# A change to a kernel

A Trainium2 kernel in raw Bass. Each change is traced through the code before it is run; then its result is given, and at the end why.

## The inputs

From the reference program:

~~~python
D_MODEL = 1024
BATCH = 1
SEQ = 512
DEPTH = 1
POOL_WINDOWS = (2, 4, 8, 16)
POOL_GROUPS = len(POOL_WINDOWS)
POOL_GROUP_W = 128
POOL_W = POOL_GROUPS * POOL_GROUP_W
N_HEADS = 8
HEAD_DIM = 64
N_KV_GROUPS = 2
HEADS_PER_GROUP = N_HEADS // N_KV_GROUPS
ATTN_W = N_HEADS * HEAD_DIM
KV_W = N_KV_GROUPS * HEAD_DIM
N_KV_SLOTS = 6
N_NSA_BRANCHES = 3
CMP_BLOCK = 32
CMP_STRIDE = 16
CMP_HIDDEN = 128
SEL_BLOCK = 64
N_SELECT = 16
WINDOW = 512
QUERY_CHUNK = 16
ROPE_THETA = 500000.0
ROT_DIM = HEAD_DIM // 4
N_MERGE = 2
D_FF = 2816
CONV_WIDTH = 3
IN_W = POOL_W + ATTN_W + N_KV_SLOTS * KV_W + N_HEADS * N_NSA_BRANCHES + N_MERGE * D_MODEL
RMS_EPS = 1e-6
NEG_INF = -1e30
SEL_FORCE = 1e9
DEPTH_2 = 2
CHUNK = 64
Q_BLOCK = 128
EPS = 1e-6
GLA_HEADS = 4
GLA_DK = 64
GLA_DV = 128
GLA_RANK = 16
GLA_TAU = 16.0
DSA_HEADS = 4
DSA_HD = 128
IDX_HEADS = 8
IDX_HD = 64
TOPK_MAX = 256
DIFF_HEADS = 4
DIFF_HD = 64
BR_W = 512
N_BRANCH = 3
N_IN = int(sum(SIZES))
F32 = jnp.float32
def setup_inputs(seed=0):
    out = dict(first_inputs(seed))
    for name, value in second_inputs(seed + 1).items():
        if name != "x":
            out[name + "_2"] = value
    return out
def setup_inputs(seed=0):
    import zlib
    import numpy as np
    out = dict(_drawn_inputs(seed))
    spreads = {}
    factors = {'q_norm_g': 8.0,
     'k_norm_g': 8.0,
     'conv_b': 8.0,
     'norm_g_2': 2.858,
     'gla_ba_2': 2.958,
     'gla_norm_g_2': 7.579,
     'dsa_qn_g_2': 8.0,
     'dsa_kn_g_2': 8.0,
     'diff_qn_g_2': 8.0,
     'diff_kn_g_2': 8.0,
     'diff_lq1_2': 3.294,
     'diff_lk1_2': 8.0,
     'diff_lk2_2': 8.0}
    for name, (base, spread) in spreads.items():
        noise = np.random.default_rng([zlib.crc32(name.encode()), seed]).standard_normal(out[name].shape)
        drawn = base * np.exp(spread * noise) if base else spread * noise
        out[name] = jnp.asarray(drawn.astype(out[name].dtype))
    for name, factor in factors.items():
        out[name] = (out[name] * factor).astype(out[name].dtype)
    return out
~~~

## The kernel

This version passes the check below. Parts that the changes do not touch are left out, as marked.

~~~python
from contextlib import ExitStack
import numpy as np
import concourse.bass as bass
from concourse import mybir
F32 = mybir.dt.float32
F32R = mybir.dt.float32r
BF16 = mybir.dt.bfloat16
I32 = mybir.dt.int32
ALU = mybir.AluOpType
ACT = mybir.ActivationFunctionType
AX = mybir.AxisListType
P = 128
S = 512
D = 1024
KT = D // P
# ... lines 16 to 18 left out
ROT = 16
THETA = 500000.0
N_CMP = 31
CMP_STRIDE = 16
# ... lines 23 to 27 left out
CH = 64
# ... lines 29 to 37 left out
V_PE = 128
V_GLA, V_DQ, V_DK, V_CQ, V_CK = 192, 194, 196, 198, 200
V_LAM = 202
NVEC = 210
C_ID, C_BLK, C_ONE, C_PERM, C_SUF = 0, 128, 256, 384, 512
C_IND = 640
C_CNT = 642
C_INVF, C_SGN, C_VALID, C_EPS, C_ONES1 = 706, 707, 708, 709, 710
# ... lines 46 to 48 left out
NCST = 769
M_ID, M_TRI, M_CH, M_CMP = 0, 128, 256, 384
NMSK = 512
# ... lines 52 to 67 left out
    at, c, t = {}, 0, 0
    for name, n, per in sections:
        at[name] = (c, n, t, per)
# ... lines 71 to 77 left out
def section(name, l=None):
    if l is None:
        return POS1[name]
    c, n, t, per = POS2[name]
    return CHUNKS1 + CHUNKS2 * l + c, n, TILES1 + TILES2 * l + t, per
def two_block_kernel(nc, x_in, pos_in, w_in, vec_in, cst_in, msk_in, cmpw_in, small_in, spread_in, out):
    with ExitStack() as ctx:
        def sb(name, shape, dt):
            return ctx.enter_context(nc.sbuf_tensor(name, shape, dt))
        def sem(name):
            return ctx.enter_context(nc.semaphore(name))
# ... lines 89 to 92 left out
        vec, cst, msk = sb("vec", [P, NVEC], F32), sb("cst", [P, NCST], F32), sb("msk", [P, NMSK], BF16)
        stat = sb("stat", [P, 64], F32)
        work = sb("work", [P, 15360], F32)
        split = sb("split", [P, 11328], F32R)
        pp = [ctx.enter_context(nc.psum_tensor(f"pp{i}", [P, S], F32)) for i in range(2)]
        ps = [ctx.enter_context(nc.psum_tensor(f"ps{i}", [P, S], F32)) for i in range(2)]
        pt = [ctx.enter_context(nc.psum_tensor(f"pt{i}", [P, S], F32)) for i in range(2)]
        po = [ctx.enter_context(nc.psum_tensor(f"po{i}", [P, S], F32)) for i in range(2)]
        def wv(at, *dims):
            n = int(np.prod(dims))
            v = work[:, at:at + n]
            if len(dims) == 2:
                v = v.rearrange("p (a b) -> p a b", a=dims[0])
            elif len(dims) == 3:
                v = v.rearrange("p (a b c) -> p a b c", a=dims[0], b=dims[1])
            return v
# ... lines 109 to 118 left out
        def con(c, n=1):
            return cst[:, c:c + n]
        ident, blk, ones, perm, suf = (con(c, P) for c in (C_ID, C_BLK, C_ONE, C_PERM, C_SUF))
        idb = msk[:, M_ID:M_ID + P]
        raw_in = [sem(f"raw_in{i}") for i in range(2)]
        w_hi, w_lo = sem("w_hi"), sem("w_lo")
        mm_done = sem("mm_done")
        evac = sem("evac")
        const_in = sem("const_in")
        stage = {e: sem(f"stage_{e}") for e in ("pe", "act", "dve", "pool")}
        sq_ready, ss_done, root_ready = sem("sq_ready"), sem("ss_done"), sem("root_ready")
        nrm_ready, nrm_hi = sem("nrm_ready"), sem("nrm_hi")
        h_even, h_odd = sem("h_even"), sem("h_odd")
        hn_sq, hn_ss, hn_root, hn_out = sem("hn_sq"), sem("hn_ss"), sem("hn_root"), sem("hn_out")
        hn_inv, hn_bc, spread_in_sb = sem("hn_inv"), sem("hn_bc"), sem("spread_in_sb")
        hn_perm, hn_rope = sem("hn_perm"), sem("hn_rope")
# ... lines 135 to 141 stand in the diff
        o_out, ring_in, v_in = sem("o_out"), sem("ring_in"), sem("v_in")
        cs_ready, cs_sub, cs_exp, cs_p = sem("cs_ready"), sem("cs_sub"), sem("cs_exp"), sem("cs_p")
        ct_done, ct_out = sem("ct_done"), sem("ct_out")
        pool_in, pool_mm, poolw_in = sem("pool_in"), sem("pool_mm"), sem("poolw_in")
        part_hi = sem("part_hi")
        ff_conv, ff_sig, ff_prod, ff_hi = sem("ff_conv"), sem("ff_sig"), sem("ff_prod"), sem("ff_hi")
        ff_lo = sem("ff_lo")
        ix_done, ix_relu = sem("ix_done"), sem("ix_relu")
        y_ready, y_lo, m_lo = sem("y_ready"), sem("y_lo"), sem("m_lo")
        lam_in, lam_sum, lam_exp = sem("lam_in"), sem("lam_sum"), sem("lam_exp")
        o_done, pool_out = sem("o_done"), sem("pool_out")
        wa2_in, z_done, g_exp, g_la = sem("wa2_in"), sem("z_done"), sem("g_exp"), sem("g_la")
        suf_done, decayed, kdec_ready = sem("suf_done"), sem("decayed"), sem("kdec_ready")
        u_done, state_ready, gla_o = sem("u_done"), sem("state_ready"), sem("gla_o")
        out_done = sem("out_done")
        stage_no = {e: 0 for e in stage}
        block = ctx.enter_context(nc.Block())
        def stage_end(eng, me):
            eng.drain().then_inc(stage[me], 1)
            stage_no[me] += 1
            for other in stage:
                if other != me:
                    eng.wait_ge(stage[other], stage_no[me])
# ... lines 165 to 212 left out
        def pe_tm(pe, name, l, cols, at=0, stride=256, tile0=0, chunk_waits=True):
            c0, n, t0, per = section(name, l)
            par0, slot0 = par_of(name, l)
            for k in range(n):
                slot = (slot0 + k) % 2
                if chunk_waits:
                    pe.wait_ge(w_lo, c0 + k + 1)
                wh, wl = weights(slot, KT, stride)
                for i in range(QT):
                    def product(bank):
                        for x in range(KT):
                            tt = slice(i * P, i * P + P)
                            last = three(bank[:, 0:cols], (hhi[:, x, tt], hlo[:, x, tt]),
                                         (wh[:, x, at:at + cols], wl[:, x, at:at + cols]), x == 0, x == KT - 1)
                        return last
                    pe_tile(pe, t0 + k * per + tile0 + i, (par0 + k * per + tile0 + i) % 2, product)
# ... lines 229 to 231 left out
        def act_tiles(act, name, l, evacuate):
            c0, n, t0, per = section(name, l)
            par0, slot0 = par_of(name, l)
            def body(j):
                for k in range(min(2, n)):
                    for m in range(per):
                        t = t0 + (2 * j + k) * per + m
                        act.wait_ge(mm_done, t + 1)
                        evacuate(pp[(par0 + k * per + m) % 2], (2 * j + k) * per + m, m).then_inc(evac, 1)
                    act_next(act, name, l, c0 + 2 * j + k, (slot0 + k) % 2)
            pairs(act, max(1, n // 2), body, peel=is_last(name, l))
# ... lines 243 to 247 left out
        def dve_next(dve, name, l, after=None):
            c0, n, t0, per = section(name, l)
            _, slot0 = par_of(name, l)
            def body(j):
                for k in range(min(2, n)):
                    if not is_last(name, l) or c0 + 2 * j + k + 2 < CHUNKS:
                        dve_conv(dve, c0 + 2 * j + k + 2, (slot0 + k) % 2)
                    if after is not None:
                        for m in range(per):
                            after((2 * j + k) * per + m, t0 + (2 * j + k) * per + m)
            pairs(dve, max(1, n // 2), body, peel=is_last(name, l))
        T_SQ, T_ROOT, T_RR, T_T = 0, 1024, 1536, 2048
        def act_norm(act, n):
# ... lines 261 to 265 left out
            nc.scalar.activation(wv(T_ROOT, 512), ps[0][:, :], ACT.Sqrt, scale=1.0 / D,
                                 bias=con(C_EPS)).then_inc(root_ready, 1)
            for k in range(KT):
                act.wait_ge(nrm_ready, KT * n + k + 1)
                nc.scalar.activation(hhi[:, k, :], wv(T_T + 512 * k, 512), ACT.Copy).then_inc(nrm_hi, 1)
# ... lines 271 to 284 left out
        def dve_norm(dve, n, gain):
            dve.wait_ge(root_ready, n + 1)
            inverse_root(dve, wv(T_RR, 512), wv(T_ROOT, 512), ps[0][:, :], D)
            for k in range(KT + 2):
                if k < KT:
                    nc.vector.scalar_tensor_tensor(out=wv(T_T + 512 * k, 512), in0=xT[:, k, :], scalar=gain(k),
                                                   in1=wv(T_RR, 512), op0=ALU.mult, op1=ALU.mult).then_inc(nrm_ready, 1)
# ... lines 292 to 296 left out
        def pool_norm(pool, n):
            for k in range(0, KT, 2):
                pool.wait_ge(nrm_hi, KT * n + k + 1)
                nc.gpsimd.tensor_tensor(hlo[:, k, :], wv(T_T + 512 * k, 512), hhi[:, k, :].bitcast(F32),
# ... lines 301 to 324 stand in the diff
                    _, width, _, dim, _, spread = items[s]
# ... lines 326 to 334 stand in the diff
                                     stop=True).then_inc(hn_bc, 1)
                if s >= 1:
                    src, width, _, _, tables, _ = items[s - 1]
                    if tables is not None:
                        pe.wait_ge(hn_out, base + s)
                        if r >= 2:
# ... lines 341 to 357 stand in the diff
                dve.drain()
            for s, (src, width, gain, _, tables, _) in enumerate(items):
                dve.wait_ge(hn_bc, base + s + 1)
# ... lines 361 to 378 stand in the diff
        prod_f = wv(4096, KT, S)
        gp_f, vl_f, dn_f = wv(0, KT, S), wv(4096, KT, S), wv(8192, KT, S)
# ... lines 381 to 391 left out
        c_f = wv(8192, 4, S)
# ... lines 393 to 409 left out
        P1, P_DSA, P_DIFF = 12800, 10240, 10240
# ... lines 411 to 413 left out
        def pe_scores(pe, u, i, q, k, rows, mask):
# ... lines 415 to 417 left out
            bank = ps[i % 2]
            three(bank[:, 0:w], [x[rows, i * P:i * P + P] for x in q], [x[rows, 0:w] for x in k], True, False)
            at, mk = mask(i)
# ... lines 421 to 430 left out
        def pe_transpose(pe, v, kb, exps, diags):
# ... lines 432 to 435 left out
            for i in range(kb, QT):
                for n, (src, diag) in enumerate(zip(exps, diags)):
                    last = nc.tensor.matmul(pt[kb % 2][:, (i - kb) * P:(i - kb + 1) * P],
# ... lines 439 to 489 left out
        def pe_branch(pe, name, l, operand, ready):
            c0, n, t0, per = section(name, l)
            par0, slot0 = par_of(name, l)
            for k in range(n):
# ... lines 494 to 496 left out
                for m in range(4):
                    def product(bank):
                        for x in range(4):
# ... lines 500 to 502 left out
                            last = three(bank[:, :], (wh[:, x, cc], wl[:, x, cc]), (y[0][:, x, :], y[1][:, x, :]),
# ... lines 504 to 509 left out
        def y_rows(g):
            return slice(64 * g, 64 * g + 64)
# ... lines 512 to 517 left out
        HN_LAYER = 8 + 8 + 4 + 4
# ... lines 519 to 526 left out
        def layer_items(l):
            dsa = [(a_f[:, t, :], S, col(V_DQ + l), P, None, C_ID) for t in range(4)]
            dsa += [(b_f[:, t, :], S, col(V_DK + l), P, None, C_S128) for t in range(4)]
            diff = [(a_f[:, t, :], S, col(V_CQ + l), 64, None, C_ID) for t in range(4)]
            diff += [(b_f[:, t, :], S, col(V_CK + l), 64, None, None) for t in range(4)]
            diff_o = [(a_f[:, t, :], S, con(C_1ML + l), P, None, C_ID) for t in range(4)]
            gla_o_ = [(a_f[:, t, :], S, col(V_GLA + l), P, None, C_ID) for t in range(4)]
            return dsa, diff, diff_o, gla_o_
        def y_parts(pe, n):
            return lambda k, x: pe.wait_ge(y_lo, 8 + 4 * n + x + 1)
        def pe_layer(pe, l):
            dsa, diff, diff_out, gla_out = layer_items(l)
            hb = HN1 + HN_LAYER * l
# ... lines 540 to 545 stand in the diff
            wh, wl = weights(slot0, KT, 256)
            def ik_product(bank):
                for x in range(KT):
                    last = three(bank[:, :], (wh[:, x, 0:P], wl[:, x, 0:P]), (hhi[:, x, :], hlo[:, x, :]), x == 0, x == KT - 1)
# ... lines 550 to 558 stand in the diff
                    e = 24 * l + 8 * (i - 1) + hd
                    if e >= 2:
                        pe.wait_ge(ix_relu, e - 1)
                    rows = y_rows(hd % 2)
                    three(ps[e % 2][:, 0:P * (i + 1)], [x[rows, hd // 2, i * P:i * P + P] for x in iqr],
                          [x[rows, 0:P * (i + 1)] for x in ikr], True, True).then_inc(ix_done, 1)
            stage_end(pe, "pe")
            for s in range(4 + 2):
                if s < 4:
                    pe.wait_ge(ring_in, 4 + 8 * l + s + 1)
                for i in range(QT + 1):
# ... lines 570 to 573 left out
                    if s >= 2 and i < QT:
# ... lines 575 to 578 left out
                        pe_pv(pe, U1 + 8 * l + s - 2, i, vr[s % 2], po[s % 2], i == 0, i == 3)
            stage_end(pe, "pe")
            pe_fm(pe, "bz", l, h, KT, 256)
            pe_fm(pe, "bgate", l, h, KT, 256)
# ... lines 583 to 593 stand in the diff
                    pe.wait_ge(ring_in, 4 + 8 * l + 4 + s + 1)
                for comp in range(2):
                    for i in range(QT):
                        if s < 4:
                            pe_scores(pe, U1 + 12 * l + 4 + 2 * s + comp, i, qr[s % 2], kr[s % 2], y_rows(comp), chunked)
# ... lines 599 to 620 left out
            for i in range(QT):
                last = nc.tensor.matmul(ps[i // 2][:, 256 * (i % 2):256 * (i % 2) + 256], alr_f[0:17, i * P:i * P + P],
# ... lines 623 to 627 left out
            for hp in range(2):
                for i in range(QT):
                    last = nc.tensor.matmul(pp[0][:, 8 * hp + 2 * i:8 * hp + 2 * i + 2], la_f[:, i, hp * P:hp * P + P],
                                            con(C_IND, 2), start=True, stop=True)
            last.then_inc(suf_done, 1)
            pe.wait_ge(kdec_ready, l + 1)
            for c in range(8 + 1):
                if c < 8:
                    i, rows = c // 2, y_rows(c % 2)
                    if c >= 1:
                        pe.wait_ge(state_ready, 8 * l + c)
                    for hp in range(2):
                        last = nc.tensor.matmul(pp[1][:, 256 * hp:256 * hp + 256], kd_f[rows, i, hp * P:hp * P + P],
                                                gv_f[rows, i, 256 * hp:256 * hp + 256], start=True, stop=True)
                    last.then_inc(u_done, 1)
                if c >= 1:
                    pe.wait_ge(state_ready, 8 * l + c)
                    for hd in range(4):
                        rows = y_rows(hd % 2)
                        bank = (po[0], po[1], ps[0], ps[1])[hd]
                        last = nc.tensor.matmul(bank[:, CH * (c - 1):CH * c],
                                                st_f[(c - 1) % 2][rows, hd // 2, P * (hd % 2):P * (hd % 2) + P],
                                                gq_f[rows, hd // 2, CH * (c - 1):CH * c], start=True, stop=True)
                    last.then_inc(gla_o, 1)
            stage_end(pe, "pe")
            pe_hn(pe, hb + 20, 4 + 4 * l, 0, gla_out, 6144, 6144 + 1536)
# ... lines 654 to 659 left out
        def act_layer(act, l):
            dsa, diff, diff_out, gla_out = layer_items(l)
# ... lines 662 to 678 stand in the diff
                    e = 24 * l + 8 * (i - 1) + hd
                    act.wait_ge(ix_done, e + 1)
                    if e - 24 * l >= 2:
                        act.wait_ge(post, POST_IX(l) + e - 24 * l - 1)
                    nc.scalar.activation(relu_f[e % 2][:, 0:P * (i + 1)], ps[e % 2][:, 0:P * (i + 1)], ACT.Relu,
                                         scale=0.125).then_inc(ix_relu, 1)
            stage_end(act, "act")
            for s in range(4 + 2):
# ... lines 687 to 697 left out
                if 2 <= s < 6:
                    act.wait_ge(pv_done, U1 + 8 * l + s - 2 + 1)
                    nc.scalar.activation(a_f[:, s - 2, :], po[s % 2][:, :], ACT.Copy).then_inc(o_out, 1)
            stage_end(act, "act")
            act_tiles(act, "bz", l, copy_to(z_f, ACT.Silu))
            act_tiles(act, "bgate", l, copy_to(gate_f, ACT.Sigmoid))
            act_y(act, 3 * l)
# ... lines 705 to 717 stand in the diff
                    for i in range(QT):
                        if s < 4:
# ... lines 720 to 722 left out
                            act_exp(act, u, i, wv(P_DIFF + TRI * (2 * (s % 2) + comp), TRI))
# ... lines 724 to 728 left out
                if 2 <= s < 6:
                    act.wait_ge(pv_done, U1 + 8 * l + 4 + s - 2 + 1)
                    nc.scalar.activation(a_f[:, s - 2, :], po[s % 2][:, :], ACT.Copy).then_inc(o_out, 1)
# ... lines 732 to 774 left out
        def act_y(act, n):
            for x in range(4):
                act.wait_ge(y_ready, 4 * n + x + 1)
                nc.scalar.activation(yr[0][:, x, :], a_f[:, x, :], ACT.Copy).then_inc(part_hi, 1)
# ... lines 779 to 790 left out
        def dve_branch(dve, name, l, b):
            c0, n, t0, per = section(name, l)
            _, slot0 = par_of(name, l)
# ... lines 794 to 798 left out
        def dve_y(dve, z_name, gate_name, l):
            c0, n, t0, per = section(z_name, l)
            def after(nn, t):
                dve.wait_ge(evac, t + 1)
                nc.vector.tensor_tensor(tile(a_f, nn), tile(a_f, nn), tile(z_f, nn), ALU.mult).then_inc(y_ready, 1)
            dve_next(dve, z_name, l, after)
            dve_next(dve, gate_name, l)
        def dve_layer(dve, l):
# ... lines 807 to 817 stand in the diff
                sc, m8 = sc_f[i % 2][:, 0:w], stat[:, 48:56]
                for hd in range(8):
# ... lines 820 to 822 left out
                    if hd == 0:
                        nc.vector.tensor_scalar(sc, r, iw_f[:, i, hd:hd + 1], None, ALU.mult).then_inc(post, 1)
                    else:
                        dve.drain()
                        nc.vector.scalar_tensor_tensor(out=sc, in0=r, scalar=iw_f[:, i, hd:hd + 1], in1=sc,
                                                       op0=ALU.mult, op1=ALU.add).then_inc(post, 1)
# ... lines 829 to 854 left out
                        dve.wait_ge(tr_done, 4 * v)
                    make_diag(diag_dsa, rcp[0]).then_inc(diag_ready, 1)
# ... lines 857 to 865 stand in the diff
            dve.drain().then_inc(lam_in, 1)
            dve.wait_ge(lam_exp, l + 1)
# ... lines 868 to 874 stand in the diff
                    for i in range(QT):
                        if s < 4:
# ... lines 877 to 913 left out
            nc.vector.tensor_scalar(la_f, la_f, 1.0 / 16, None, ALU.mult).then_inc(g_la, 1)
            dve.wait_ge(decayed, l + 1)
            nc.vector.tensor_tensor(kd_f, gk_f, za_f, ALU.mult).then_inc(kdec_ready, 1)
            for c in range(8):
# ... lines 918 to 920 left out
                for hp in range(2):
# ... lines 922 to 924 left out
                    else:
                        nc.vector.scalar_tensor_tensor(out=new, in0=st_f[(c - 1) % 2][:, hp, :], scalar=dec_f[:, hp, c:c + 1],
                                                       in1=pp[1][:, 256 * hp:256 * hp + 256], op0=ALU.mult, op1=ALU.add)
                dve.drain().then_inc(state_ready, 1)
            stage_end(dve, "dve")
            dve_hn(dve, hb + 20, 4 + 4 * l, 0, gla_out, 6144 + 1024, 6144 + 1536, 6144 + 2048)
# ... lines 931 to 933 left out
            dve_next(dve, "wout2", l, lambda n, t: dve_add_x(dve, prod_f, n, t))
            stage_end(dve, "dve")
# ... lines 936 to 942 stand in the diff
                nc.gpsimd.tensor_tensor(lo, src, hi.bitcast(F32), ALU.subtract)
            stage_end(pool, "pool")
# ... lines 945 to 949 left out
            def v_ring(s, v):
                if s >= 2:
                    pool.wait_ge(pv_done, v - 1)
                split_pool(pool, vr[s % 2], c_f[:, :, s * P:s * P + P]).then_inc(v_in, 1)
# ... lines 954 to 957 left out
            for s in range(4):
                if s < 2:
                    pool.wait_ge(ex_done, 4 * (U1 + 12 * l + s + 1))
                    ring(s + 2)
                else:
# ... lines 963 to 969 stand in the diff
            v_ring(0, 0)
            v_ring(1, 0)
# ... lines 972 to 988 left out
        def act_ff(act, r, k):
# ... lines 990 to 993 left out
            nc.scalar.activation(mr[0][:, k, :], gp_f[:, k, :], ACT.Copy).then_inc(ff_hi, 1)
        @block.tensor
        def _(pe):
# ... lines 997 to 999 left out
            pe_fm(pe, "u", None, h, KT, 256, h_ready(pe, 0))
            pe_fm(pe, "q", None, h, KT, 256)
# ... lines 1002 to 1029 stand in the diff
            stage_end(pe, "pe")
            for s in range(U1 + 2):
                if s < U1:
                    hd, b = s // 2, s % 2
                    t, g = hd // 2, hd % 2
                    if b == 0:
# ... lines 1036 to 1039 left out
                        rows = y_rows(g)
                        for i in range(QT):
                            three(pp[0][:, 32 * i:32 * i + 32], [x[rows, i * P:i * P + P] for x in qr[t % 2]],
                                  [x[rows, :] for x in kcr], True, False)
                            last = nc.tensor.matmul(pp[0][:, 32 * i:32 * i + 32], idb,
                                                    msk[:, M_CMP + 32 * i:M_CMP + 32 * i + 32],
                                                    start=False, stop=True)
                        last.then_inc(cs_ready, 1)
                for i in range(QT + 1):
# ... lines 1049 to 1052 left out
                    if s >= 2 and i < QT:
# ... lines 1054 to 1058 left out
                        if v % 2 == 1 and i == 3:
                            pe.wait_ge(ct_out, hv + 1)
                            last = nc.tensor.matmul(po[hv % 2][:, :], vc_f[0:32, :], ct_f[0:32, :],
                                                    start=False, stop=True)
                            last.then_inc(o_done, 1)
                if s < U1 and s % 2 == 1:
# ... lines 1065 to 1068 left out
                    for i in range(QT):
                        last = nc.tensor.transpose(pp[1][0:32, i * P:i * P + P], cp_f[:, i, :], ident)
# ... lines 1071 to 1095 left out
        def _(act):
# ... lines 1097 to 1100 left out
            nc.scalar.activation(sin_t, wv(T + 1024, S), ACT.Sin).then_inc(rope_sin, 1)
            nc.scalar.activation(cos_t, wv(T + 1536, S), ACT.Sin)
# ... lines 1103 to 1134 stand in the diff
            stage_end(act, "act")
            for s in range(U1 + 2):
# ... lines 1137 to 1150 left out
                if s < U1 and s % 2 == 1:
# ... lines 1152 to 1155 left out
                    nc.scalar.activation(ct_f[0:32, :], pp[1][0:32, :], ACT.Copy).then_inc(ct_out, 1)
                if s >= 3 and s % 2 == 1:
# ... lines 1158 to 1160 left out
                    nc.scalar.activation(q_f[y_rows(g), t, :], po[hv % 2][y_rows(g), :], ACT.Copy).then_inc(o_out, 1)
# ... lines 1162 to 1195 left out
        def _(dve):
# ... lines 1197 to 1217 left out
            nc.vector.tensor_scalar(kk, redc, float(np.pi), -TWO_PI, ALU.is_gt, ALU.mult)
            dve.drain()
            nc.vector.tensor_tensor(redc, redc, kk, ALU.add)
# ... lines 1221 to 1223 left out
            nc.vector.tensor_scalar(sin_t, sin_t, con(C_SGN), None, ALU.mult)
            nc.vector.memset(kc_f, 0.0)
# ... lines 1226 to 1241 stand in the diff
            stage_end(dve, "dve")
            for s in range(U1 + 2):
# ... lines 1244 to 1287 left out
            for g, w in enumerate(WINDOWS):
                src = u_f[:, g, :]
                cur, span, bufs = src, 1, [pa, pb]
# ... lines 1291 to 1316 left out
            for r in range(3):
                c0, n, t0, per = section(f"up{r}")
                for k in range(ROUNDS[r]):
# ... lines 1320 to 1322 left out
                    dve.wait_ge(evac, t0 + 2 * k + 1)
# ... lines 1324 to 1331 left out
                    nc.vector.tensor_scalar(y, y, col(V_CONVB + ft), None, ALU.add).then_inc(ff_conv, 1)
                    dve.wait_ge(evac, t0 + 2 * k + 2)
# ... lines 1334 to 1337 left out
                    nc.vector.tensor_tensor(gp, gp, sg_f[:, k % 2, :], ALU.mult).then_inc(ff_prod, 1)
                dve_next(dve, f"down{r}", None, lambda n, t: dve_add_x(dve, dn_f, n, t))
# ... lines 1340 to 1342 left out
        @block.gpsimd
        def _(pool):
# ... lines 1345 to 1351 stand in the diff
                split_pool(pool, kr[b], ksw_f[:, b, :])
                split_pool(pool, vr[b], v_f[:, :, b * P:b * P + P])
            split_pool(pool, kcr, kc_f)
# ... lines 1355 to 1387 left out
        def _(sp):
# ... lines 1389 to 1413 left out
    def columns(m, width=256):
# ... lines 1415 to 1420 left out
    kv = w[:, 1024:1792].reshape(D, 6, P)
# ... lines 1422 to 1432 left out
    first = 0
# ... lines 1434 to 1477 left out
    for kv in range(2):
# ... lines 1479 to 1487 left out
def _constants():
# ... lines 1489 to 1500 left out
    inv = THETA ** (-np.arange(ROT // 2) * 2.0 / ROT)
# ... lines 1502 to 1519 left out
    heads = np.repeat(np.eye(16), 64, axis=1).astype(np.float32)
    is_key = np.zeros((2, 8, P), np.float32)
    is_key[0, [0, 1, 6]] = is_key[1, 4:8] = 1
    spread = heads * np.where(is_key == 1, 0.125, 1).reshape(2, 1, 8 * P)
    return c, m, spread.astype(np.float32)
def kernel(**inputs):
    import concourse.bacc as bacc
# ... lines 1527 to 1533 stand in the diff
    wa2[16] = a["gla_ba_2"]
    arrays = {
        "x_t": np.ascontiguousarray(a["x"][0].T.reshape(KT, P, S).transpose(1, 0, 2)),
        "positions": np.ascontiguousarray(np.broadcast_to(a["positions"][0].astype(np.int32), (P, S))),
        "weights": _stream(a),
# ... lines 1539 to 1545 stand in the diff
        "spread": spread,
    }
    nc = bacc.Bacc("TRN2", target_bir_lowering=False, num_devices=1)
    args = [nc.dram_tensor(name, v.shape, mybir.dt.from_np(v.dtype), kind="ExternalInput").ap()
            for name, v in arrays.items()]
# ... lines 1551 to 1555 left out
~~~

## The check

Each version is built for the chip and then run in the instruction-level simulator with its race detector on. The run must end, and the outputs must be finite and agree with the reference within bounds. A version can fail by a data race, a semaphore race, a deadlock, NaN or inf, wrong values, a read of memory that it has not written, or a refusal by the build. The simulator fills memory that was never written with NaN and refuses most reads of bytes that still belong to an earlier tile.

## Change 1, to the kernel above

~~~diff
--- before.py
+++ after.py
@@ -135,7 +135,7 @@
         post = sem("post")
         rope_red, rope_sin = sem("rope_red"), sem("rope_sin")
         cmp_in, blk_ready, hid_done, hid_out = sem("cmp_in"), sem("blk_ready"), sem("hid_done"), sem("hid_out")
-        kvc_done, kvc_out = sem("kvc_done"), sem("kvc_out")
+        kvc_done = sem("kvc_done")
         sc_ready, mx_ready, ex_done = sem("sc_ready"), sem("mx_ready"), sem("ex_done")
         diag_ready = sem("diag_ready")
         tr_done, pt_hi, pt_lo, pv_done = sem("tr_done"), sem("pt_hi"), sem("pt_lo"), sem("pv_done")
@@ -301,24 +301,35 @@
                                         ALU.subtract).then_inc(h_even, 1)
         def h_ready(pe, n):
             return lambda x: pe.wait_ge(h_odd if x % 2 else h_even, KT // 2 * n + x // 2 + 1)
+        def act_squares(act, base, items, sq, bufs, first=0):
+            for s in range(first, len(items)):
+                src, width = items[s][0:2]
+                if s >= bufs:
+                    act.wait_ge(hn_ss, base + s - bufs + 1)
+                nc.scalar.activation(wv(sq + 512 * (s % bufs), 512)[:, 0:width], src, ACT.Square).then_inc(hn_sq, 1)
+        def act_roots(act, base, items, root):
+            dim = items[0][3]
+            rows = 8 * P // dim
+            act.wait_ge(hn_ss, base + len(items))
+            nc.scalar.activation(wv(root, 512)[0:rows, :], po[1][0:rows, :], ACT.Sqrt, scale=1.0 / dim,
+                                 bias=con(C_EPS)[0:rows, :]).then_inc(hn_root, 1)
+        def act_spread(act, call, at):
+            act.dma_start(wv(at, 8 * P)[0:16, :], spread_in[min(call, 1)]).then_inc(spread_in_sb, 16)
         def act_hn(act, base, call, items, sq, root):
             if items[0][3] == 64:
-                act.dma_start(wv(root + 1536, 8 * P)[0:16, :], spread_in[min(call, 1)]).then_inc(spread_in_sb, 16)
-            for s, (src, width, _, dim, _, _) in enumerate(items):
-                if s >= 2:
-                    act.wait_ge(hn_ss, base + s - 1)
-                nc.scalar.activation(wv(sq + 512 * (s % 2), 512)[:, 0:width], src, ACT.Square).then_inc(hn_sq, 1)
-            act.wait_ge(hn_ss, base + len(items))
-            rows = 8 * P // dim
-            nc.scalar.activation(wv(root, 512)[0:rows, :], po[1][0:rows, :], ACT.Sqrt, scale=1.0 / dim,
-                                 bias=con(C_EPS)[0:rows, :]).then_inc(hn_root, 1)
-        def pe_hn(pe, base, call, rbase, items, sq, inv):
+                act_spread(act, call, root + 1536)
+            act_squares(act, base, items, sq, 2)
+            act_roots(act, base, items, root)
+        def pe_sums(pe, base, items, sq, bufs):
             for s, (_, width, _, dim, _, _) in enumerate(items):
                 pe.wait_ge(hn_sq, base + s + 1)
                 pick = con(C_E64 + 14 - 2 * s, 16) if dim == 64 else con(C_E128 + 7 - s, 8)
-                nc.tensor.matmul(po[1][0:pick.shape[1], 0:width], pick, wv(sq + 512 * (s % 2), 512)[:, 0:width],
+                nc.tensor.matmul(po[1][0:pick.shape[1], 0:width], pick, wv(sq + 512 * (s % bufs), 512)[:, 0:width],
                                  start=(s == 0), stop=(s == len(items) - 1)).then_inc(hn_ss, 1)
+        def pe_spread(pe, base, call, rbase, items, inv, spread_at):
             pe.wait_ge(hn_inv, call + 1)
+            if items[0][3] == 64:
+                pe.wait_ge(spread_in_sb, 16 * (1 + (call + 2) // 4))
             r = 0
             for s in range(len(items) + 1):
                 if s < len(items):
@@ -326,9 +337,7 @@
                     if s >= 2:
                         pe.wait_ge(hn_out, base + s - 1)
                     if dim == 64:
-                        if s == 0:
-                            pe.wait_ge(spread_in_sb, 16 * (1 + (call + 2) // 4))
-                        rows, lhs = 16, wv(inv + 1024 + s * P, P)[0:16, :]
+                        rows, lhs = 16, wv(spread_at + s * P, P)[0:16, :]
                     else:
                         rows, lhs = 8, con(spread + s)[0:8, :].broadcast_to([8, P])
                     nc.tensor.matmul(ps[s % 2][:, 0:width], lhs, wv(inv, 512)[0:rows, 0:width], start=True,
@@ -341,17 +350,21 @@
                             pe.wait_ge(hn_rope, rbase + r - 1)
                         nc.tensor.matmul(pt[r % 2][:, 0:width], perm, src, start=True, stop=True).then_inc(hn_perm, 1)
                         r += 1
-        def dve_hn(dve, base, call, rbase, items, root, inv, tmp):
+        def pe_hn(pe, base, call, rbase, items, sq, inv):
+            pe_sums(pe, base, items, sq, 2)
+            pe_spread(pe, base, call, rbase, items, inv, inv + 1024)
+        def dve_inverse(dve, call, items, root, inv):
             dim = items[0][3]
             rows = 8 * P // dim
             dve.wait_ge(hn_root, call + 1)
             inverse_root(dve, wv(inv, 512)[0:rows, :], wv(root, 512)[0:rows, :], po[1][0:rows, :], dim)
             dve.drain().then_inc(hn_inv, 1)
-            def rotate(s, r):
+        def dve_scale(dve, base, rbase, items, tmp):
+            def rotate(s):
                 src, width, _, _, (cos, sin), _ = items[s]
                 t2 = wv(tmp, 512)[:, 0:width]
-                dve.wait_ge(hn_perm, rbase + r + 1)
-                nc.vector.tensor_tensor(t2, pt[r % 2][:, 0:width], sin, ALU.mult).then_inc(hn_rope, 1)
+                dve.wait_ge(hn_perm, rbase + s + 1)
+                nc.vector.tensor_tensor(t2, pt[s % 2][:, 0:width], sin, ALU.mult).then_inc(hn_rope, 1)
                 nc.vector.tensor_tensor(src, src, cos, ALU.mult)
                 dve.drain()
                 nc.vector.tensor_tensor(src, src, t2, ALU.add)
@@ -361,18 +374,21 @@
                 nc.vector.scalar_tensor_tensor(out=src, in0=src, scalar=gain, in1=ps[s % 2][:, 0:width], op0=ALU.mult,
                                                op1=ALU.mult).then_inc(hn_out, 1)
                 if tables is not None and s >= 1:
-                    rotate(s - 1, s - 1)
+                    rotate(s - 1)
             if items[-1][4] is not None:
-                rotate(len(items) - 1, len(items) - 1)
+                rotate(len(items) - 1)
+        def dve_hn(dve, base, call, rbase, items, root, inv, tmp):
+            dve_inverse(dve, call, items, root, inv)
+            dve_scale(dve, base, rbase, items, tmp)
         u_f, q_f, kcv_f, ksw_f = wv(0, 4, S), wv(2048, 4, S), wv(4096, 2, S), wv(5120, 2, S)
         v_f, g_f = wv(6144, 4, 256), wv(7168, 4, 24)
         kc_f, vc_f = wv(7264, 32), wv(7296, P)
         cos_t, sin_t = wv(7424, S), wv(7936, S)
         T = 8448
         w1_f = wv(T, 32, P)
-        blk_f = wv(T + 4096, 32, N_CMP)
-        hid_f = wv(T + 4096 + 992, 2, 32)
-        cw2 = wv(T + 5152, 2, P)
+        blk_f = [wv(T + 4096 + 992 * kv, 16, 2 * N_CMP) for kv in range(2)]
+        hid_f = [wv(T + 6080 + 64 * kv, 64) for kv in range(2)]
+        cw2 = wv(T + 6208, 2, P)
         cp_f, ct_f = wv(T, 4, 32), wv(T + 128, S)
         poolw = wv(T + 2048, 4, P)
         mg_f, br_f = wv(4096, 16, S), wv(12288, 2, S)
@@ -540,6 +556,7 @@
             pe_norm(pe, 2 + l)
             for name in ("bq", "bk", "iq"):
                 pe_fm(pe, name, l, h, KT, 256, h_ready(pe, 2 + l) if name == "bq" else None)
+            pe_sums(pe, hb, dsa, 0, 8)
             c0, n, t0, per = section("ik", l)
             par0, slot0 = par_of("ik", l)
             pe.wait_ge(w_lo, c0 + 1)
@@ -550,9 +567,8 @@
                 return last
             pe_tile(pe, t0, par0, ik_product)
             pe_tm(pe, "ik", l, 8, at=P, tile0=1, chunk_waits=False)
+            pe_spread(pe, hb, 1 + 4 * l, 0, dsa, 13312, None)
             pe_tm(pe, "bv", l, 256)
-            stage_end(pe, "pe")
-            pe_hn(pe, hb, 1 + 4 * l, 0, dsa, 0, 0 + 1536)
             stage_end(pe, "pe")
             for i in range(1, QT):
                 for hd in range(8):
@@ -583,11 +599,11 @@
             pe_branch(pe, "bbr", l, lambda k: yr, y_parts(pe, 3 * l))
             pe_fm(pe, "cq", l, h, KT, 256)
             pe_fm(pe, "ck", l, h, KT, 256)
+            pe_sums(pe, hb + 8, diff, 10240, 8)
             pe_tm(pe, "cv", l, 256)
-            stage_end(pe, "pe")
             pe.wait_ge(lam_in, l + 1)
             nc.tensor.matmul(po[0][:, 0:2], ones, lam[:, 0:2], start=True, stop=True).then_inc(lam_sum, 1)
-            pe_hn(pe, hb + 8, 2 + 4 * l, 0, diff, P_DIFF, P_DIFF + 1536)
+            pe_spread(pe, hb + 8, 2 + 4 * l, 0, diff, 14848, 10240)
             stage_end(pe, "pe")
             for s in range(4 + 2):
                 if s < 4:
@@ -662,17 +678,18 @@
             hb = HN1 + HN_LAYER * l
             act_norm(act, 2 + l)
             act_tiles(act, "bq", l, copy_to(a_f))
+            act_squares(act, hb, dsa[0:4], 0, 8)
             act_tiles(act, "bk", l, copy_to(b_f))
+            act_squares(act, hb, dsa, 0, 8, first=4)
             act_tiles(act, "iq", l, copy_to(iq_f))
+            act_roots(act, hb, dsa, 12800)
             act_tiles(act, "ik", l, lambda bank, n, m: nc.scalar.activation(
                 ik_f if m == 0 else iw_f[:, m - 1, :], bank[:, :] if m == 0 else bank[:, 0:8], ACT.Copy))
-            act_tiles(act, "bv", l, lambda bank, n, m: nc.scalar.activation(
-                c_f[:, m, 256 * (n // 4):256 * (n // 4) + 256], bank[:, 0:256], ACT.Copy))
-            stage_end(act, "act")
-            act_hn(act, hb, 1 + 4 * l, dsa, 0, 0 + 1024)
             for x in range(5):
                 dst, src = (iqr[0][:, x, :], iq_f[:, x, :]) if x < 4 else (ikr[0], ik_f)
                 nc.scalar.activation(dst, src, ACT.Copy).then_inc(part_hi, 1)
+            act_tiles(act, "bv", l, lambda bank, n, m: nc.scalar.activation(
+                c_f[:, m, 256 * (n // 4):256 * (n // 4) + 256], bank[:, 0:256], ACT.Copy))
             stage_end(act, "act")
             for i in range(1, QT):
                 for hd in range(8):
@@ -705,13 +722,15 @@
             act_branch(act, "bbr", l, POST_BR(l, 0), br2_f)
             act.wait_ge(post, POST_BR(l, 1))
             act_tiles(act, "cq", l, copy_to(a_f))
+            act_squares(act, hb + 8, diff[0:4], 10240, 8)
             act_tiles(act, "ck", l, copy_to(b_f))
+            act_squares(act, hb + 8, diff, 10240, 8, first=4)
+            act_roots(act, hb + 8, diff, 14336)
+            act_spread(act, 2 + 4 * l, 10240)
             act_tiles(act, "cv", l, lambda bank, n, m: nc.scalar.activation(
                 c_f[:, m, 256 * (n // 4):256 * (n // 4) + 256], bank[:, 0:256], ACT.Copy))
-            stage_end(act, "act")
             act.wait_ge(lam_sum, l + 1)
             nc.scalar.activation(lam[:, 2:4], po[0][:, 0:2], ACT.Exp).then_inc(lam_exp, 1)
-            act_hn(act, hb + 8, 2 + 4 * l, diff, P_DIFF, P_DIFF + 1024)
             stage_end(act, "act")
             for s in range(4 + 2):
                 for comp in range(2):
@@ -807,11 +826,14 @@
             dsa, diff, diff_out, gla_out = layer_items(l)
             hb = HN1 + HN_LAYER * l
             dve_norm(dve, 2 + l, lambda k: col(V_N2 + 8 * l + k))
-            for name in ("bq", "bk", "iq", "ik", "bv"):
+            for name in ("bq", "bk", "iq"):
                 dve_next(dve, name, l)
-            stage_end(dve, "dve")
+            dve_inverse(dve, 1 + 4 * l, dsa, 12800, 13312)
+            dve_next(dve, "ik", l)
+            dve.wait_ge(evac, section("bv", l)[2])
             nc.vector.tensor_scalar(iw_f, iw_f, float(8 ** -0.5), None, ALU.mult)
-            dve_hn(dve, hb, 1 + 4 * l, 0, dsa, 0 + 1024, 0 + 1536, 0 + 2048)
+            dve_scale(dve, hb, 0, dsa, None)
+            dve_next(dve, "bv", l)
             stage_end(dve, "dve")
             for i in range(1, QT):
                 w = P * (i + 1)
@@ -857,9 +879,10 @@
             stage_end(dve, "dve")
             dve_y(dve, "bz", "bgate", l)
             dve_branch(dve, "bbr", l, 0)
-            for name in ("cq", "ck", "cv"):
-                dve_next(dve, name, l)
-            stage_end(dve, "dve")
+            dve_next(dve, "cq", l)
+            dve_next(dve, "ck", l)
+            dve_inverse(dve, 2 + 4 * l, diff, 14336, 14848)
+            dve_next(dve, "cv", l)
             v0 = V_LAM + 4 * l
             for x in range(2):
                 nc.vector.tensor_tensor(lam[:, x:x + 1], col(v0 + 2 * x), col(v0 + 2 * x + 1), ALU.mult)
@@ -868,7 +891,7 @@
             nc.vector.tensor_tensor(lam[:, 4:5], lam[:, 3:4], lam[:, 2:3], ALU.subtract)
             dve.drain()
             nc.vector.tensor_tensor(lam[:, 4:5], lam[:, 4:5], con(C_LINIT + l), ALU.subtract)
-            dve_hn(dve, hb + 8, 2 + 4 * l, 0, diff, P_DIFF + 1024, P_DIFF + 1536, P_DIFF + 2048)
+            dve_scale(dve, hb + 8, 0, diff, None)
             stage_end(dve, "dve")
             for s in range(4 + 1):
                 for comp in range(2):
@@ -936,7 +959,6 @@
         def pool_layer(pool, l):
             p0 = PART1 + PART_LAYER * l
             pool_norm(pool, 2 + l)
-            stage_end(pool, "pool")
             for x in range(5):
                 hi, lo, src = (iqr[0][:, x, :], iqr[1][:, x, :], iq_f[:, x, :]) if x < 4 else (ikr[0], ikr[1], ik_f)
                 pool.wait_ge(part_hi, p0 + x + 1)
@@ -963,7 +985,6 @@
                     v_ring(s, U1 + 8 * l + 0 + s)
             stage_end(pool, "pool")
             pool_y(pool, 3 * l, p0 + 5)
-            stage_end(pool, "pool")
             stage_end(pool, "pool")
             ring(0)
             ring(1)
@@ -1002,28 +1023,22 @@
             pe_fm(pe, "cmp", None, h, KT, 256)
             pe_fm(pe, "ksw", None, h, KT, 256)
             pe_tm(pe, "vsw", None, 256)
-            pe_tm(pe, "nsag", None, 24)
-            stage_end(pe, "pe")
+            pe.wait_ge(cmp_in, 32)
             for kv in range(2):
                 pe.wait_ge(blk_ready, kv + 1)
-                pe.wait_ge(cmp_in, 32 + 16 * kv)
-                for g in range(2):
-                    rows = y_rows(g)
-                    for l in range(32):
-                        last = nc.tensor.matmul(ps[g][:, 0:N_CMP], w1_f[rows, l, :], blk_f[rows, l, :],
-                                                start=(l == 0), stop=(l == 31))
-                    last.then_inc(hid_done, 1)
-                pe.wait_ge(hid_out, 2 * kv + 2)
-                if kv:
-                    pe.wait_ge(kvc_out, 2)
-                for g in range(2):
-                    if kv == 0:
-                        last = nc.tensor.matmul(pt[g][:, 0:N_CMP], cw2[:, 0, :], hid_f[:, g, 0:N_CMP],
-                                                start=True, stop=True)
-                    else:
-                        last = nc.tensor.matmul(pt[g][0:N_CMP, 0:64], hid_f[:, g, 0:N_CMP], cw2[:, 1, 0:64],
-                                                start=True, stop=True)
-                    last.then_inc(kvc_done, 1)
+                for x in range(16):
+                    last = nc.tensor.matmul(ps[kv][:, 0:2 * N_CMP], w1_f[:, 16 * kv + x, :], blk_f[kv][:, x, :],
+                                            start=(x == 0), stop=(x == 15))
+                last.then_inc(hid_done, 1)
+            pe.wait_ge(hid_out, 1)
+            nc.tensor.matmul(pt[0][:, 0:2 * N_CMP], cw2[:, 0, :], hid_f[0][:, 0:2 * N_CMP], start=True,
+                             stop=True).then_inc(kvc_done, 1)
+            pe.wait_ge(hid_out, 2)
+            for g in range(2):
+                last = nc.tensor.matmul(pt[1][0:N_CMP, 64 * g:64 * g + 64], hid_f[1][:, N_CMP * g:N_CMP * g + N_CMP],
+                                        cw2[:, 1, 0:64], start=True, stop=True)
+            last.then_inc(kvc_done, 1)
+            pe_tm(pe, "nsag", None, 24)
             stage_end(pe, "pe")
             pe_hn(pe, 0, 0, 0, k_items, T, T + 1536)
             stage_end(pe, "pe")
@@ -1103,32 +1118,23 @@
             stage_end(act, "act")
             act_norm(act, 0)
             act.wait_ge(h_odd, KT // 2)
-            act.dma_start(w1_f, cmpw_in[0]).then_inc(cmp_in, 16)
+            act.dma_start(w1_f, cmpw_in).then_inc(cmp_in, 16)
             act.dma_start(cw2, small_in[:, 4 * P:6 * P].rearrange("p (v n) -> p v n", v=2)).then_inc(cmp_in, 16)
             act_tiles(act, "u", None, copy_to(u_f))
             act_tiles(act, "q", None, copy_to(q_f))
             act_tiles(act, "cmp", None, copy_to(kcv_f))
             act_tiles(act, "ksw", None, copy_to(ksw_f))
             act_tiles(act, "vsw", None, lambda bank, n, m: nc.scalar.activation(v_f[:, m, :], bank[:, 0:256], ACT.Copy))
+            for kv in range(2):
+                act.wait_ge(hid_done, kv + 1)
+                nc.scalar.activation(hid_f[kv][:, 0:2 * N_CMP], ps[kv][:, 0:2 * N_CMP], ACT.Silu).then_inc(hid_out, 1)
+            act.wait_ge(kvc_done, 1)
+            for g in range(2):
+                nc.scalar.activation(kc_f[y_rows(g), 0:N_CMP], pt[0][y_rows(g), N_CMP * g:N_CMP * g + N_CMP], ACT.Copy)
+            act.wait_ge(kvc_done, 2)
+            nc.scalar.activation(vc_f[0:N_CMP, :], pt[1][0:N_CMP, 0:P], ACT.Copy)
             act_tiles(act, "nsag", None,
                       lambda bank, n, m: nc.scalar.activation(g_f[:, m, :], bank[:, 0:24], ACT.Sigmoid))
-            stage_end(act, "act")
-            for kv in range(2):
-                for g in range(2):
-                    act.wait_ge(hid_done, 2 * kv + g + 1)
-                    if kv == 0 and g == 1:
-                        act.dma_start(w1_f, cmpw_in[1]).then_inc(cmp_in, 16)
-                    if kv == 1 and g == 0:
-                        act.wait_ge(kvc_done, 2)
-                    nc.scalar.activation(hid_f[:, g, 0:N_CMP], ps[g][:, 0:N_CMP], ACT.Silu).then_inc(hid_out, 1)
-                for g in range(2):
-                    act.wait_ge(kvc_done, 2 * kv + g + 1)
-                    if kv == 0:
-                        nc.scalar.activation(kc_f[y_rows(g), 0:N_CMP], pt[g][y_rows(g), 0:N_CMP],
-                                             ACT.Copy).then_inc(kvc_out, 1)
-                    else:
-                        nc.scalar.activation(vc_f[0:N_CMP, y_rows(g)], pt[g][0:N_CMP, 0:64],
-                                             ACT.Copy).then_inc(kvc_out, 1)
             stage_end(act, "act")
             act_hn(act, 0, 0, k_items, T, T + 1024)
             stage_end(act, "act")
@@ -1226,16 +1232,20 @@
             nc.vector.memset(vc_f, 0.0)
             stage_end(dve, "dve")
             dve_norm(dve, 0, lambda k: col(V_MIX + k))
-            for name in ("u", "q", "cmp", "ksw", "vsw", "nsag"):
+            for name in ("u", "q", "cmp", "ksw"):
                 dve_next(dve, name, None)
-            stage_end(dve, "dve")
+            dve.wait_ge(evac, section("ksw")[2])
             for kv in range(2):
-                if kv == 1:
-                    dve.wait_ge(hid_done, 2)
-                src = kcv_f[:, kv, :]
-                taps = bass.AP(src.tensor, src.offset, [src.ap[0], [1, 32], [CMP_STRIDE, N_CMP]])
-                pe_b = vec[:, V_PE + 32 * kv:V_PE + 32 * kv + 32].unsqueeze(2).broadcast_to([P, 32, N_CMP])
-                nc.vector.tensor_tensor(blk_f, taps, pe_b, ALU.add).then_inc(blk_ready, 1)
+                for odd in range(2):
+                    for g in range(2):
+                        src = kcv_f[y_rows(g), kv, :]
+                        taps = bass.AP(src.tensor, src.offset + odd, [src.ap[0], [2, 16], [CMP_STRIDE, N_CMP]])
+                        pos = vec[y_rows(g), V_PE + 32 * kv:V_PE + 32 * kv + 32]
+                        pos = bass.AP(pos.tensor, pos.offset + odd, [pos.ap[0], [2, 16], [0, N_CMP]])
+                        nc.vector.tensor_tensor(blk_f[kv][y_rows(odd), :, N_CMP * g:N_CMP * g + N_CMP], taps, pos, ALU.add)
+                dve.drain().then_inc(blk_ready, 1)
+            for name in ("vsw", "nsag"):
+                dve_next(dve, name, None)
             stage_end(dve, "dve")
             dve_hn(dve, 0, 0, 0, k_items, T + 1024, T + 1536, T + 2048)
             stage_end(dve, "dve")
@@ -1345,7 +1355,6 @@
             pool.wait_ge(const_in, 80)
             stage_end(pool, "pool")
             pool_norm(pool, 0)
-            stage_end(pool, "pool")
             stage_end(pool, "pool")
             stage_end(pool, "pool")
             for b in range(2):
@@ -1527,7 +1536,7 @@
     from concourse.bass_utils import run_bass_kernel_spmd
     a = {k: np.asarray(v) for k, v in inputs.items()}
     cst, msk, spread = _constants()
-    w1 = a["cmp_w1"][0].transpose(0, 2, 1, 3)
+    w1 = a["cmp_w1"][0].reshape(2, 16, 2, 64, P).transpose(2, 3, 0, 1, 4)
     w2 = a["cmp_w2"][0].transpose(1, 0, 2)
     wa2 = np.zeros((P, LAYERS, 256), np.float32)
     wa2[0:16] = a["gla_wa2_2"].transpose(1, 0, 2)
@@ -1539,7 +1548,7 @@
         "vectors": _vectors(a),
         "constants": cst,
         "masks": msk,
-        "cmp_w1": np.ascontiguousarray(np.concatenate([w1, w1], axis=1)),
+        "cmp_w1": np.ascontiguousarray(w1.reshape(P, 32, P)),
         "small": np.ascontiguousarray(np.concatenate([
             a["pool_w"][0].transpose(1, 0, 2).reshape(P, 4 * P), np.concatenate([w2, w2], axis=2).reshape(P, 2 * P),
             wa2.reshape(P, LAYERS * 256)], axis=1)),
~~~

### Trace

1. The hunks in the diff's order.
   - Semaphore `kvc_out` goes.
   - `act_hn`, `pe_hn` and `dve_hn` split into squares, roots, sums, spread, inverse and scale.
   - `blk_f` becomes two blocks, and `hid_f` and `cw2` move in `work`.
   - The layer hunks move the DSA and diff head norms into the projection stage. Squares sit at 0 and 10240 with eight buffers, roots at 12800 and 14336, inverses at 13312 and 14848.
   - One `stage_end` goes before each norm on each engine. The Pool split of `iq` moves earlier.
   - Block 1 compression becomes 16 matmuls per `kv` on packed rows, placed between `vsw` and `nsag`.
   - The host layout of `cmp_w1` changes.

2. Space in block 1. T = 8448. `w1_f` covers 8448..12544, `blk_f` 12544..13536 and 13536..14528, `hid_f` 14528..14656, `cw2` 14656..14912. That is below 15360. The diff squares end at 14336, the root at 14848 and the inverse at 15360, which is exactly the end.

3. Packed weights. `reshape(2, 16, 2, 64, P).transpose(2, 3, 0, 1, 4)` gives row 64·odd + d and column 16·kv + x. The DVE writes `blk_f[kv][y_rows(odd), x, 31g + n]` from tap 2x + odd + 16n. The largest tap is 1 + 30 + 480 = 511, inside the row. `vec` is read at 32·kv + 2x + odd. Both inputs start at partition 64g, so they share a quadrant and the two-quadrant hang of the Trainium skill's VectorE page does not arise. The 16 products cover all 32 taps.

4. Second matmul. `pt[0][:, 0:62]` holds (g, n) columns on duplicated weight rows, and the copy takes rows 64g and columns 31g. For v, `pt[1][0:31, 64g:64g+64]` takes `hid_f[1]` columns 31g..31g+31. Its second `start` clears only flag bits of the bank, and the first product is finished. The values agree.

5. Does compression deadlock? The DVE waits for `evac` at the first tile of `ksw`, so all `cmp` tiles are out. It fills both blocks, each closed by `dve.drain().then_inc(blk_ready, 1)`. PE waits `cmp_in` 32, the sum of exactly two loads, then `blk_ready` 1 and 2. ACT waits `hid_done` 1 and 2 and increments `hid_out`; PE waits 1 and 2, then signals `kvc_done` 1 and 2. PE reaches `nsag` afterwards, and ACT's `nsag` tiles follow the copies. No engine waits on a later one of its own.

6. Removed `kvc_out` and the two `w1_f` loads: the separate `pt` banks and the single load remove the reuse. ACT reads `ps[0]` while PE fills `ps[1]`, which are different banks.

7. Stage counts. Block 1 loses one on each of PE, ACT, DVE and Pool. A layer loses one after `bv` and one after `cv` on PE, ACT and DVE. Pool loses one after `pool_norm` and one after `pool_y`. The counts stay equal.

8. DSA order. PE does `bq`, `bk`, `iq`, then the sums, `ik`, spread, `bv`. ACT squares after `bq` and `bk`, evacuates `iq`, and `act_roots` waits `hn_ss` base + 8. `dve_inverse` waits `hn_root` 2 + 4l and signals `hn_inv`. `pe_spread` waits the same number. The DVE converts for `ik` and waits for the `ik` evacuations, which PE produces before the spread. No cycle. `spread_at` None is not evaluated for dim 128.

9. Does the square area 0..4096 collide with the norm's T_T? ACT waits for `mm_done` of `bq`, whose matmuls waited on every `h_even` and `h_odd`. The Pool and DVE reads of T_T are thus over. Where `a_f`, `b_f`, `ik_f` and `iw_f` lie is left out.

10. Diff order. `act_spread` writes 10240 after `act_roots` waited for all eight sums, so the reused squares are dead. The spread count is 16·(1 + 4//4) = 32 for call 2 and 48 for call 6, matching calls 0, 2 and 6. The `lam` matmul goes to `po[0]`, the sums stay in `po[1]`.

11. ACT's own new neighbours. `act_tiles(act, "bq", l, copy_to(a_f))` is followed by `act_squares(act, hb, dsa[0:4], 0, 8)`. ACT writes `a_f[:, t, :]` and ACT reads it in `Square`. Formerly `stage_end(act, "act")`, with its `eng.drain()`, stood between. What orders the pair now?

12. Run it with four tiles in two banks. PE cannot fill a bank again until its evacuation, so `mm_done` of tiles 2 and 3 implies that tiles 0 and 1 landed in `a_f`. Nothing printed returns to ACT after the evacuation of tiles 2 and 3. `act_squares` waits only for `s >= bufs`, which with eight buffers is never met. Squares 2 and 3 read bytes of ACT writes that no printed wait covers. `act_next` stands between, but its body is left out.

13. Is queue order enough? The Trainium skill's VectorE page says a same-engine read after write without a semaphore can be stale, naming a ScalarE accumulator case also, and that one intervening operation removed the staleness measured there. So values probably hold, yet the ordering is absent for a race detector. The kernel itself drains for such pairs: `dve.drain()` stands before `nc.vector.tensor_tensor(src, src, t2, ALU.add)` and before each step on `sc`.

14. The same holds for `act_squares(act, hb, dsa, 0, 8, first=4)` after `bk` (items 6 and 7), and for both diff calls after `cq` and `ck`. The copies `iqr[0]` from `iq_f` and `ikr[0]` from `ik_f` differ: four `iw` tiles follow `ik_f`, and their `mm_done` waits prove the earlier evacuations.

15. Weighing. Arithmetic, space, counters and stage counts close. The one open place is the ACT read of `a_f` and `b_f` tiles just written by ACT with the drain gone. It would be met in layer 0's first squares. If the hidden `act_next` orders them, or same-engine ACT order is accepted, the version would pass. The forecast leans to a data race, with moderate confidence.

Verdict before the run: it fails with a data race (chance of passing: 46 in 100).

### Result

The version failed with a data race.

~~~text
RaceCondition: Single-core race (core 0)
READ(work) without proper synchronization with prior op WRITE(work) which is Activation instruction #478, but this READ is only synchronized with Activation instructions through #476.
Prior Instruction I-11242 : ACT Activation wait:S[mm_done]>=131 out=[dt.float32@work_set+5120:[[15360, 128], [1, 512]]] in=[dt.float32@pp0_set:[[512, 128], [1, 512]], 0, 1, 0] func=ActivationFunctionType.Copy  update:S[evac]++1
Current Instruction I-11249 : ACT Activation out=[dt.float32@work_set+1024:[[15360, 128], [1, 512]]] in=[dt.float32@work_set+5120:[[15360, 128], [1, 512]], 0, 1, 0] func=ActivationFunctionType.Square  update:S[hn_sq]++1
~~~

## Trying a fix

Steps 11 to 13 found this fault. The READ is the `Square` with input `work_set+5120`, output `work_set+1024` and no wait: item `s` = 2. Its WRITE is the `Copy` from `pp0` under `mm_done` 131. A repair must supply ACT completion before every early group; `act_squares` covers all four calls.

~~~diff
--- before.py
+++ after.py
@@ -303,4 +303,5 @@
             return lambda x: pe.wait_ge(h_odd if x % 2 else h_even, KT // 2 * n + x // 2 + 1)
         def act_squares(act, base, items, sq, bufs, first=0):
+            act.drain()
             for s in range(first, len(items)):
                 src, width = items[s][0:2]
~~~

The drain lets ACT finish the copies into `a_f` or `b_f` before `Square` reads them, for both DSA groups and both diff groups; `dve.drain()` already serves the same purpose in this kernel. No semaphore count, stage count or address changes, and a drain waits on no other engine. The remaining risk is a second overlap in `work`: the wider square areas and the places of `iq_f`, `ik_f` and `iw_f` cannot all be checked from the printed lines. Chance of passing: 77 in 100.

The patched version passed the check.

The pass confirms that a drain before the squares closes the fault; no version was run on a chip. The drain also runs in `act_hn`, which calls `act_squares`; before `act_hn(act, 0, 0, k_items, T, T + 1024)` a `stage_end` already stands, so there the drain is unneeded. No run tested the second DSA call or either diff call alone.

## Why change 1 failed

The rule that decides, read from the message, is that a read must be synchronized with the earlier write even when one engine does both. Before the change `stage_end(act, "act")`, which begins with `eng.drain()`, supplied that.

On a chip the harm is unclear: the Trainium skill's VectorE page measures stale same-engine reads without a semaphore, but the plain ACT copy-to-read case is not among them.

The trace in hindsight. The forecast was right. Steps 11 and 12 decided it: "Squares 2 and 3 read bytes of ACT writes that no printed wait covers". The failing run confirms square 2 only; square 3 and the calls that step 14 adds were not reached before the drain was in. Step 12 left the body of `act_next` open; the result settles that it does not order this pair. The patched version adds no drain before the `iqr` copies and passes, which agrees with step 14 on them.

Too broad, step 1: "One `stage_end` goes before each norm on each engine". It holds for the DSA and diff norms on PE, ACT and DVE, but block 1 loses the one before compression, and the one before the `k_items` norm stays.

False, step 4: "duplicated weight rows". `np.concatenate([w2, w2], axis=2)` duplicates the columns of `cw2`, which become the duplicated rows of `pt[0]`; the values still agree.

False, step 8: "the `ik` evacuations, which PE produces". PE produces the tiles, and ACT evacuates them in `act_tiles(act, "ik", l, ...)` after `act_roots`, which waits only for sums that PE issues before `ik`; there is still no cycle.

Too broad, step 13: "before each step on `sc`". The printed `hd == 0` branch has no drain; only the later steps have one.

Step 9 left `a_f` open; the message puts `a_f[:, 2, :]` at 5120, so `a_f` likely starts at 4096, where the squares end. Steps 12 and 14 lean on the left-out body of `pe_tile`.

To carry over. When a change removes a barrier between an engine's writes and its own later reads of those bytes, check what tells that engine its own last writes are complete: here, with two PSUM banks, waits on the matmul counter reach the earlier tiles but not the last ones.
